# A change to a kernel

A Trainium2 kernel in Tile. Each change is traced through the code before it is run; then its result is given, and at the end why.

## The inputs

From the reference program:

~~~python
D_MODEL = 1024
BATCH = 1
SEQ = 256
DEPTH = 2
N_MIXERS = 2
HEAD_DIM = 64
FOX_HEADS = D_MODEL // HEAD_DIM
DIL_HEADS = D_MODEL // HEAD_DIM
DIL_CONFIGS = ((128, 1), (512, 4), (2048, 16))
N_DIL_GROUPS = len(DIL_CONFIGS)
ROPE_THETA = 500000.0
ROPE_DIM = HEAD_DIM // 4
D_FF = 2816
Q_BLOCK = 128
EPS = 1e-6
MACARON_WEIGHT = 0.5
N_SUBLAYERS = 3
N_FOX_LAYERS = (DEPTH + 1) // 2
N_DIL_LAYERS = DEPTH // 2
FOX_IN = 3 * FOX_HEADS * HEAD_DIM + FOX_HEADS
DIL_IN = N_DIL_GROUPS * 3 * DIL_HEADS * HEAD_DIM
kernel_name = "hybrid_fox_dilated_macaron_adaln"
_drawn_inputs = setup_inputs
def setup_inputs(seed: int = 0) -> dict:
    key = jax.random.key(seed)
    ks = jax.random.split(key, 20)
    D = D_MODEL
    nrm = jax.random.normal
    x = nrm(ks[0], (BATCH, SEQ, D), jnp.float32)
    c = nrm(ks[1], (BATCH, D), jnp.float32)
    offs = jax.random.randint(ks[2], (BATCH, 1), 0, 4096, dtype=jnp.int32)
    positions = (offs + jnp.arange(SEQ, dtype=jnp.int32)[None, :]).astype(jnp.int32)
    mod_w = nrm(ks[3], (DEPTH, D, N_SUBLAYERS * 3 * D), jnp.float32) * (0.5 * D ** -0.5)
    mod_b = nrm(ks[4], (DEPTH, N_SUBLAYERS * 3 * D), jnp.float32) * 0.01
    norm_g = 1.0 + 0.02 * nrm(ks[5], (DEPTH, N_SUBLAYERS, D), jnp.float32)
    ffn_w_gate = nrm(ks[6], (DEPTH, 2, D, D_FF), jnp.float32) * D ** -0.5
    ffn_w_up = nrm(ks[7], (DEPTH, 2, D, D_FF), jnp.float32) * D ** -0.5
    ffn_w_down = nrm(ks[8], (DEPTH, 2, D_FF, D), jnp.float32) * D_FF ** -0.5
    fox_w_in = nrm(ks[9], (N_FOX_LAYERS, D, FOX_IN), jnp.float32) * D ** -0.5
    fox_b_f = jax.random.uniform(ks[10], (N_FOX_LAYERS, FOX_HEADS), jnp.float32, 1.0, 6.0)
    fox_q_g = 1.0 + 0.02 * nrm(ks[11], (N_FOX_LAYERS, HEAD_DIM), jnp.float32)
    fox_k_g = 1.0 + 0.02 * nrm(ks[12], (N_FOX_LAYERS, HEAD_DIM), jnp.float32)
    fox_w_out = nrm(ks[13], (N_FOX_LAYERS, FOX_HEADS * HEAD_DIM, D), jnp.float32) * (FOX_HEADS * HEAD_DIM) ** -0.5
    dil_w_in = nrm(ks[14], (N_DIL_LAYERS, D, DIL_IN), jnp.float32) * D ** -0.5
    dil_q_g = 1.0 + 0.02 * nrm(ks[15], (N_DIL_LAYERS, N_DIL_GROUPS, HEAD_DIM), jnp.float32)
    dil_k_g = 1.0 + 0.02 * nrm(ks[16], (N_DIL_LAYERS, N_DIL_GROUPS, HEAD_DIM), jnp.float32)
    dil_w_out = nrm(ks[17], (N_DIL_LAYERS, DIL_HEADS * HEAD_DIM, D), jnp.float32) * (DIL_HEADS * HEAD_DIM) ** -0.5
    return {"x": x, "c": c, "positions": positions, "mod_w": mod_w, "mod_b": mod_b,
            "norm_g": norm_g, "ffn_w_gate": ffn_w_gate, "ffn_w_up": ffn_w_up,
            "ffn_w_down": ffn_w_down, "fox_w_in": fox_w_in, "fox_b_f": fox_b_f,
            "fox_q_g": fox_q_g, "fox_k_g": fox_k_g, "fox_w_out": fox_w_out,
            "dil_w_in": dil_w_in, "dil_q_g": dil_q_g, "dil_k_g": dil_k_g, "dil_w_out": dil_w_out}
def setup_inputs(seed=0):
    import zlib
    import numpy as np
    out = dict(_drawn_inputs(seed))
    spreads = {}
    factors = {'mod_b': 5.295,
     'norm_g': 8.0,
     'fox_q_g': 8.0,
     'fox_k_g': 8.0,
     'dil_q_g': 8.0,
     'dil_k_g': 8.0}
    for name, (base, spread) in spreads.items():
        noise = np.random.default_rng([zlib.crc32(name.encode()), seed]).standard_normal(out[name].shape)
        drawn = base * np.exp(spread * noise) if base else spread * noise
        out[name] = __import__('jax').numpy.asarray(drawn.astype(out[name].dtype))
    for name, factor in factors.items():
        out[name] = (out[name] * factor).astype(out[name].dtype)
    return out
~~~

## The kernel

This version passes the check below. Parts that the changes do not touch are left out, as marked.

~~~python
import heapq
from collections import deque
from contextlib import ExitStack
import concourse.bass as bass
import concourse.tile as tile
from concourse import mybir
from concourse._compat import with_exitstack
F32 = mybir.dt.float32
F32R = mybir.dt.float32r
I32 = mybir.dt.int32
BF16 = mybir.dt.bfloat16
AF = mybir.ActivationFunctionType
OP = mybir.AluOpType
AX = mybir.AxisListType
P = 128
D = 1024
S = 256
NT = S // P
KT = D // P
DFF = 2816
NF = DFF // P
H = 16
HD = 64
HG = 4
ROPE = 8
lo8, hi8 = slice(0, ROPE), slice(ROPE, 2 * ROPE)
OPEN_PE = 0
OPEN_GROUPS = (2, 2, 2, 1, 1)
OPEN_HEAD = 4
# ... lines 30 to 44 stand in the diff
LAG = 4
FIRST = 4
TURN1 = 3
PUMP_FFN = 50
PUMP_FOX = 32
PUMP_DIL = 70
MOD_DELAY = 4
ACT_DELAY = 3
NORM_FOX = 5
NORM_DIL = 9
RAWS = 4
AHEAD = 6
MAN = 0
RI_DELAY = 1
SLACK = 50000.0
AT_LEAST = 2
BEHIND = 2
SLIP = 1000.0
REL = 1
QUIET0 = 5
QUIET1 = 0
QUIETM = 8
HEAD_GAP = 2
MODS_A = ((0, 0, 2), (0, 1, 0), (0, 1, 1))
MODS_FOX = ((0, 1, 2), (0, 2, 0), (0, 2, 1))
MODS_B = ((0, 2, 2), (1, 0, 0), (1, 0, 1))
MODS_B2 = ((1, 0, 2), (1, 1, 0), (1, 1, 1))
MODS_DIL = ((1, 1, 2), (1, 2, 0), (1, 2, 1))
MODS_C = ((1, 2, 2),)
NG = H // HG
CUM = P
GW = HG * HD
DIL = ((128, 1), (512, 4), (2048, 16))
ND = len(DIL)
EPS = 1e-6
NEG = -1.0e30
BIG = 3.0e38
MAGIC = 12582912.0
# ... lines 83 to 88 left out
def trunk_kernel(ctx, tc, x_in, c_in, positions, mod_w, mod_b, norm_g, w_gate, w_up, w_down,
# ... lines 90 to 92 left out
    const = ctx.enter_context(tc.tile_pool(name="const", bufs=1))
    main = ctx.enter_context(tc.tile_pool(name="main", bufs=1))
# ... lines 95 to 97 left out
    ps = ctx.enter_context(tc.tile_pool(name="ps", bufs=1, space=bass.MemoryType.PSUM))
# ... lines 99 to 131 left out
    def block_bank():
        return ps.tile([P, 2, S], F32, tag="bank", bufs=8, name="block_bank")
    def bank4():
        return ps.tile([P, 4, P], F32, tag="bank", bufs=8, name="bank4")
# ... lines 136 to 158 left out
    ident = const.tile([P, P], F32, name="ident")
    nc.gpsimd.memset(ident, 0.0)
    nc.gpsimd.affine_select(out=ident, in_=ident, compare_op=OP.not_equal, fill=1.0, base=0,
                            pattern=[[-1, P]], channel_multiplier=1)
    ones = const.tile([P, P], F32R, name="ones")
    nc.gpsimd.memset(ones.bitcast(F32), 1.0)
    mhalf = const.tile([P, 8], F32, name="mhalf")
    nc.gpsimd.memset(mhalf, -0.5)
    x = []
    for t in range(NT):
        x.append(main.tile([P, D], F32, tag=f"x{t}", name=f"x{t}"))
    hTh = main.tile([P, NT, KT, P], F32R, name="hTh")
    hTl = main.tile([P, NT, KT, P], F32R, name="hTl")
    ccols = const.tile([P, 1, KT], F32, name="ccols")
    gbcol = const.tile([P, 3, KT], F32, name="gbcol")
    ccol, (g00, shift_b, scale_b) = ccols[:, 0, :], (gbcol[:, i, :] for i in range(3))
    quiet = [0, 0]
    class Weights:
        def __init__(self):
            self.plan, self.raws, self.parts, self.stamps = [], [], [], []
            self.loaded = self.hi = self.lo = self.used = self.live = 0
            self.started = False
        def load(self):
            if self.loaded < len(self.plan):
# ... lines 183 to 186 left out
                self.raws.append(raw)
# ... lines 188 to 192 left out
        def split_hi(self):
# ... lines 194 to 196 left out
            act.copy(wh, self.raws[self.hi])
            self.parts.append((wh, wl))
            self.stamps.append(now[0])
            self.hi += 1
            self.live += 1
        def split_lo(self):
            wh, wl = self.parts[self.lo]
            dve.tensor_sub(wl, self.raws[self.lo], wh.bitcast(F32))
# ... lines 205 to 227 left out
    class Mods:
        def __init__(self, order):
            self.steps = [(v, k) for v in order for k in range(KT)]
            self.loaded, self.done, self.open = 0, 0, 0
            self.raws, self.biases, self.dst = deque(), deque(), {}
# ... lines 233 to 244 left out
        def load(self):
            if self.loaded < len(self.steps):
# ... lines 247 to 250 left out
                self.raws.append(raw)
                self.loaded += 1
        def run(self):
            v, k = self.steps[self.done]
            l, s, j = v
            if k == 0:
                assert not self.open
                self.open += 1
                self.acc = main.tile([P, D], F32, tag="acc", bufs=1, name="acc")
            acc, raw = self.acc, self.raws.popleft()
            dve.scalar_tensor_tensor(acc, raw, ccol[:, k:k + 1], self.bias_tile if k == 0 else acc,
                                           op0=OP.mult, op1=OP.add)
# ... lines 263 to 273 left out
        def finish(self, v, acc):
            def hi():
# ... lines 276 to 280 left out
                act.copy(ah, acc)
                at(1, lambda: lo(ah, al))
            def lo(ah, al):
                dve.tensor_sub(al, acc, ah.bitcast(F32))
                for h in range(2):
                    sl = slice(h * 512, (h + 1) * 512)
                    at(MOD_DELAY, lambda sl=sl, h=h: spread(sl, ah[:, sl], al[:, sl], h))
            def spread(sl, ah, al, h):
                dst = mods[v]
                bp = bank()
                pe.matmul(bp, ones, ah, start=True, stop=False)
                pe.matmul(bp, ones, al, start=False, stop=True)
                if v[2] == 1:
                    dve.scalar_tensor_tensor(dst[:, sl], bp, 1.0, dst[:, sl], op0=OP.add, op1=OP.mult)
                elif v[2] == 2 and v[1] != 1:
                    act.activation(dst[:, sl], bp, AF.Copy, scale=0.5)
                else:
                    act.copy(dst[:, sl], bp)
# ... lines 299 to 320 left out
    def mm_blocks(o, k, wh, wl, first, last):
        for i in range(4):
            blk, out_i = slice(i * P, (i + 1) * P), o[i // 2][:, i % 2]
# ... lines 324 to 330 left out
    def square(t, h, ss):
        junk = main.tile([P, 512], BF16, tag="junk", bufs=2, name="junk")
        act.activation(junk, x[t][:, h * 512:(h + 1) * 512], AF.Square, scale=1.0 / 32.0,
                             accum_out=ss[:, h:h + 1])
    def rms_scale(ss):
        ms = main.tile([P, 1], F32, tag="msq", bufs=4, name="msq")
        dve.scalar_tensor_tensor(ms, ss[:, 0:1], EPS, ss[:, 1:2], op0=OP.add, op1=OP.add)
# ... lines 338 to 340 left out
    class Boundary:
# ... lines 342 to 347 left out
        def half(self, h):
            return slice(h * 512, (h + 1) * 512)
# ... lines 350 to 352 left out
        def add(self, h):
            t, sl = self.t, self.half(h)
            dve.tensor_add(x[t][:, sl], x[t][:, sl], self.g[h])
            if self.last:
                dst = out[0].rearrange("(j r) d -> r j d", r=NT)[t] if n_sub > 3 else out[0, t * P:(t + 1) * P, :]
                nc.sync.dma_start(dst[:, sl], x[t][:, sl])
            else:
                square(t, h, self.ss)
        def gain(self, h):
# ... lines 362 to 367 left out
        def scale(self, h):
            if not self.last:
                dve.scalar_tensor_tensor(self.u[h], self.u[h], self.rs, mods[self.next + (0,)][:, self.half(h)],
                                               op0=OP.mult, op1=OP.add)
        def turn(self, h, low=True):
            if self.last:
                return
            t, tp, ks = self.t, bank4(), slice(h * 4, (h + 1) * 4)
            for k in range(4):
                pe.transpose(tp[:, k, :], self.u[h][:, k * P:(k + 1) * P], ident)
            act.copy(hTh[:, t, ks, :], tp)
            self.low = lambda: dve.tensor_sub(hTl[:, t, ks, :], tp, hTh[:, t, ks, :].bitcast(F32))
            if low:
                self.low()
    def two_tiles(n, n_first, products, pump):
# ... lines 383 to 389 left out
        for i in range(n):
            ready.append(weights.need())
# ... lines 392 to 398 left out
    def plan_out(n_k, src):
        for k in range(n_k):
            weights.plan.append(([D], lambda raw, k=k: [(raw, src[k * P:(k + 1) * P, :])]))
    def out_phase(n_k, ah, al, l, s, pump, ready=None):
        ys = [[bank() for _ in range(2)] for _ in range(NT)]
        def products(k, w, t, halves=(0, 1)):
            while ready is not None and (k, t) not in ready:
                tick()
            for h in halves:
                sl = slice(h * 512, (h + 1) * 512)
# ... lines 409 to 413 left out
        def last_units(t, h):
            for i in range(LAG):
                if len(ws) <= i:
                    ws.append(weights.need())
# ... lines 418 to 424 left out
        b0.add(0)
        b0.gain(0)
# ... lines 427 to 429 left out
        b0.add(1)
        b0.gain(1)
        b0.root()
        b0.scale(0)
        b0.scale(1)
# ... lines 435 to 437 left out
        at(3, lambda: b1.add(0))
# ... lines 439 to 443 left out
        b1.add(1)
        b1.gain(0)
        b1.root()
        b0.last or b0.low()
        b1.gain(1)
        b1.scale(0)
        b1.scale(1)
        at(TURN1, lambda: b1.turn(0))
        at(TURN1 + 1, lambda: b1.turn(1))
    def plan_ffn(l, i, opened):
# ... lines 454 to 456 left out
        def tail():
            for u in range(KT // 2):
                weights.plan.append(([2, 512], lambda raw, u=u: [(raw[:, :, 0:256], rows(wg, u, 2560, 256)),
# ... lines 460 to 462 left out
        for c, (c0, src) in enumerate((c0, src) for c0 in range(0, 2560, 512) for src in (wg, wu)):
            if c >= opened:
                for u in range(KT // 2):
                    weights.plan.append(([2, 512], lambda raw, u=u, c0=c0, src=src: [(raw, rows(src, u, c0, 512))]))
# ... lines 467 to 469 left out
    def ffn(l, i, s, pool, n_first, new_mods, permute=False, opening=None):
# ... lines 471 to 496 left out
        def evacuate(dh, dl, src):
            act.copy(dh, src)
# ... lines 499 to 503 left out
        def combine_lead(t, sg, up):
            dve.tensor_mul(sg[:, 0:256], sg[:, 0:256], up)
            def turn():
                tp = bank4()
                for b in range(2):
                    pe.transpose(tp[:, b, :], sg[:, b * P:(b + 1) * P], ident)
                ks = slice(NF - 2, NF)
                if permute:
                    half = P // NT
                    src = tp[:, 0:2, :].rearrange("p b (j r) -> p r b j", r=NT)
                    dh, dl = (a[:, :, ks, t * half:(t + 1) * half] for a in (aTh, aTl))
                else:
                    src = tp[:, 0:2, :]
                    dh, dl = (a[:, t, ks, :] for a in (aTh, aTl))
# ... lines 518 to 538 left out
    def open_trunk(wg, wu, pool):
# ... lines 540 to 550 left out
        def columns(rows, n, cols):
            cps = bank()
            pe.transpose(cps[:, 0:n * KT], rows, ident[0:n * KT, 0:n * KT])
            dve.tensor_copy(cols.rearrange("p a k -> p (a k)"), cps[:, 0:n * KT])
# ... lines 555 to 558 left out
        for n in OPEN_GROUPS:
            groups.append((k0, n))
            k0 += n
        raws, ws = {}, {}
        uses = {}
        def normalize(t):
# ... lines 565 to 568 left out
            def half(h):
                xn = main.tile([P, 512], F32, tag="u", bufs=3, name="u")
                dve.tensor_scalar(xn, x[t][:, h * 512:(h + 1) * 512], rs, None, op0=OP.mult)
                tp = bank4()
                for k in range(4):
                    pe.transpose(tp[:, k, :], xn[:, k * P:(k + 1) * P], ident)
                act.copy(xT[:, t, h * 4:(h + 1) * 4, :], tp)
            return [lambda: half(0), lambda: half(1)]
        def load_mod(q, rows):
            k0, n = groups[q]
            for k in range(rows.start, rows.stop, 2):
                raw = pool.tile([P, 2, 2, 2 * P], F32, tag="oraw", bufs=8, name="oraw")
                for i in range(2):
                    one = raw[:, i, :, 0:n * P]
                    nc.sync.dma_start(one, dram(mod_w, (k + i) * P * 9 * D + k0 * P, [[9 * D, P], [D, 2], [1, n * P]]))
                    raws[q, k + i] = one
        def load_weights(q):
            k0, n = groups[q]
            for k in range(k0, k0 + n):
                rows = slice(k * P, (k + 1) * P)
                raw = rawp.tile([P, 2, 512], F32, tag="raw", bufs=RAWS, name="raw")
                nc.sync.dma_start(raw[:, 0], wg[rows, 0:512])
                nc.sync.dma_start(raw[:, 1], wu[rows, 0:512])
                ws[0, k] = raw
                if k % 2 == 0:
                    raw = rawp.tile([P, 2, 512], F32, tag="raw", bufs=RAWS, name="raw")
                    nc.sync.dma_start(raw, wg[k * P:(k + 2) * P, 512:1024].rearrange("(k p) n -> p k n", p=P))
                    ws[1, k] = raw
        def split(key):
            raw = ws[key]
            wh = wp.tile([P, 2, 512], F32R, tag="wh", name="wh")
            wl = wp.tile([P, 2, 512], F32R, tag="wl", name="wl")
            act.copy(wh, raw)
            dve.tensor_sub(wl, raw, wh.bitcast(F32))
            ws[key] = wh, wl
            uses[key] = 2
            weights.live += 1
        accs = {}
# ... lines 607 to 617 stand in the diff
        def modulate(q, between, meanwhile):
# ... lines 619 to 625 stand in the diff
                        pe.matmul(cp[:, n * j + i:n * j + i + 1], a[:, j, i * P:(i + 1) * P], c,
                                         start=m == 0, stop=m == len(terms) - 1)
            between()
            ks = slice(k0, k0 + n)
            sb = pool.tile([P, 2, 2], F32, tag="sb", bufs=4, name="sb")
            dve.scalar_tensor_tensor(sb[:, 1, 0:n], cp[:, n:2 * n], 1.0, scale_b[:, ks], op0=OP.add, op1=OP.add)
            dve.tensor_mul(sb[:, 1, 0:n], sb[:, 1, 0:n], g00[:, ks])
            dve.tensor_add(sb[:, 0, 0:n], cp[:, 0:n], shift_b[:, ks])
            hk = pool.tile([P, NT, 2, P], F32, tag="hk", bufs=2, name="hk")
            for i in range(n):
                dve.tensor_scalar(hk[:, :, i, :], xT[:, :, k0 + i], sb[:, 1, i:i + 1], sb[:, 0, i:i + 1],
                                        op0=OP.mult, op1=OP.add)
            for t in range(NT):
                opened[0] = act.copy(hTh[:, t, ks, :], hk[:, t, 0:n])
            meanwhile()
            for t in range(NT):
                opened[1] = dve.tensor_sub(hTl[:, t, ks, :], hk[:, t, 0:n], hTh[:, t, ks, :].bitcast(F32))
        def pieces(q):
            k0, n = groups[q]
            ks = range(k0, k0 + n)
            return [(0, k, i, i) for k in ks for i in range(2)] + [(1, k - k % 2, k % 2, 2) for k in ks]
        def products(piece):
            w, wk, i, o = piece
            wh, wl = ws[w, wk]
            k = wk + (i if w else 0)
            mm_blocks(outs[o], k, wh[:, i], wl[:, i], k == 0, k == KT - 1)
            uses[w, wk] -= 1
            if not uses[w, wk]:
                weights.release()
            tick()
        def keys(q):
            k0, n = groups[q]
            return [kw for k in range(k0, k0 + n) for kw in ([(0, k), (1, k)] if k % 2 == 0 else [(0, k)])]
        nq = len(groups)
        head, rest = range(0, OPEN_HEAD), range(OPEN_HEAD, KT - OPEN_PE)
        load_mod(0, range(KT))
        load_weights(0)
        halves = normalize(0) + normalize(1)
# ... lines 664 to 666 left out
        for q in range(nq):
            todo = keys(q)
# ... lines 669 to 681 left out
                split(todo.pop(0))
            if q + 1 < nq:
                reduce(q + 1, range(OPEN_MEAN, OPEN_HEAD))
            else:
                weights.start()
            for piece in backlog:
                products(piece)
            todo = pieces(q)
            cut = len(todo) if q == nq - 1 else max(0, len(todo) - OPEN_HOLD)
            for piece in todo[:cut]:
                products(piece)
            backlog = todo[cut:]
        return outs
    def causal(ap, nblk, base):
        nc.gpsimd.affine_select(out=ap, in_=ap, compare_op=OP.is_ge, fill=NEG, base=base,
                                pattern=[[-1, nblk * P]], channel_multiplier=1)
    def head_norm(o, pool, then):
        sq = pool.tile([P, 8, HD], F32, tag="sq", bufs=1, name="sq")
        act.activation(sq.rearrange("p a b -> p (a b)"), o, AF.Square, scale=0.125)
        ms = pool.tile([P, 8], F32, tag="hms", bufs=3, name="hms")
        dve.tensor_reduce(ms, sq, axis=AX.X, op=OP.add)
        nc.gpsimd.tensor_scalar(ms, ms, EPS, None, op0=OP.add)
        rs = pool.tile([P, 8], F32, tag="hrs", bufs=3, name="hrs")
        nc.gpsimd.tensor_tensor(rs, ms, mhalf, op=OP.pow)
        def scale():
            qn = pool.tile([P, 8, HD], F32, tag="qn", bufs=2, name="qn")
            dve.tensor_tensor(qn, o.rearrange("p (a b) -> p a b", b=HD),
                                    rs[:, :, None].to_broadcast([P, 8, HD]), op=OP.mult)
            then(qn)
        at(HEAD_GAP, scale)
    turned, keep = set(), []
    def head_transpose(qn, qT, kT, t, gain):
        turned.add((id(qT), t))
        keep.append(qT)
        tp = bank4()
        for b in range(4):
            pe.transpose(tp[:, b, :], qn[:, 2 * b:2 * b + 2, :].rearrange("p a b -> p (a b)"), ident)
# ... lines 719 to 724 stand in the diff
        sums = pool.tile([P, NT, HG], F32, tag="sums", bufs=2, name="sums")
        pts = {}
        def scores(i, t):
            n, m = mask(t)
            lg = bank()
            logits(i, t, lg)
            lo = pool.tile([P, 512], F32, tag="lo", bufs=LO_BUFS, name="lo")
            nm = pool.tile([P, 1], F32, tag="nm", bufs=4, name="nm")
            dve.tensor_tensor_reduce(out=lo[:, 0:n], in0=lg[:, 0:n], in1=m, scale=-1.0, scalar=BIG,
                                           op0=OP.add, op1=OP.min, accum_out=nm)
            act.activation(lo[:, 0:n], lo[:, 0:n], AF.Exp, bias=nm, scale=-1.0,
                                 accum_out=sums[:, t, i:i + 1])
            pts[i, t] = lo
        def turn(i, t):
            n, _ = mask(t)
            nb = n // P
            lo = pts[i, t]
            tp = bank4()
            for b in range(nb):
                pe.transpose(tp[:, b, :], lo[:, b * P:(b + 1) * P], ident)
            pt = pool.tile([P, 4, P], F32, tag="pt", bufs=4, name="pt")
            act.copy(pt[:, 0:nb, :], tp[:, 0:nb, :])
            pts[i, t] = pt
        def values(i, t):
            if ob[0] is None:
                ob[0] = ps.tile([P, HG // 2, NT, P], F32, tag="bank", bufs=8, name="obank")
            o = ob[0][(i % 2) * HD:(i % 2 + 1) * HD, i // 2, t, :]
            vb = vblk(i, t)
            for b, v in enumerate(vb):
                pe.matmul(o, v, pts[i, t][:, b, :], start=b == 0, stop=b == len(vb) - 1)
        def close():
            ri = pool.tile([P, NT, HG], F32, tag="ri", bufs=2, name="ri")
            dve.reciprocal(ri, sums)
            wide = pool.tile([P, NT, HG, HD], F32, tag="on", bufs=2, name="wide")
            act.copy(wide, ri[:, :, :, None].to_broadcast([P, NT, HG, HD]))
            at(RI_DELAY, lambda: normalize(wide))
        def normalize(wide):
            rb = ps.tile([P, HG // 2, NT, P], F32, tag="bank", bufs=8, name="rbank")
# ... lines 763 to 769 stand in the diff
            ks = slice(2 * g, 2 * g + 2)
            for t in range(NT):
                act.copy(oTh[t][:, ks, :], on[:, :, t, :])
                dve.tensor_sub(oTl[t][:, ks, :], on[:, :, t, :], oTh[t][:, ks, :].bitcast(F32))
                done.update(((2 * g, t), (2 * g + 1, t)))
        for s, (i, t) in enumerate(steps):
            base = first + s * gap
            at(base, lambda i=i, t=t: scores(i, t))
            at(base + delays[0], lambda i=i, t=t: turn(i, t))
            at(max(pv_first + s * gap, base + sum(delays)), lambda i=i, t=t: values(i, t))
        at(max(pv_first, first + sum(delays)) + (len(steps) - 1) * gap, close)
    def plan_in(w, cols, kk):
        def loads(raw, u):
            r, c = [], 0
            for c0, n in cols:
                r.append((raw[:, :, c:c + n], w[u * kk * P:(u + 1) * kk * P, c0:c0 + n].rearrange("(k p) n -> p k n", p=P)))
                c += n
            return r
        for u in range(KT // kk):
            weights.plan.append(([kk, sum(n for _, n in cols)], lambda raw, u=u: loads(raw, u)))
    def in_proj(width, kk, pump, n_first=0):
        o = [bank() for _ in range(NT)]
        def products(u, wt, t):
            for i in range(kk):
                k = u * kk + i
                mm3(o[t][:, 0:width], hTh[:, t, k, :], hTl[:, t, k, :], wt[0][:, i, :], wt[1][:, i, :],
                    k == 0, k == KT - 1)
        two_tiles(KT // kk, n_first, products, pump)
# ... lines 798 to 813 stand in the diff
        for r in (0, 2 * H):
            dve.tensor_copy(idr[r:r + H, :], ident[r:r + H, r:r + H])
        gcol = const.tile([P, 2], F32, name="fgcol")
        for i, gsrc in enumerate((fox_q_g, fox_k_g)):
            for r in range(2):
                nc.sync.dma_start(gcol[r * HD:(r + 1) * HD, i:i + 1], gsrc.rearrange("o d -> d o"))
        bf = const.tile([P, NT, H], F32, name="bf")
        for t in range(NT):
            nc.sync.dma_start(bf[:, t, :], dram(fox_b_f, 0, [[0, P], [1, H]]))
        yield
        gain = const.tile([P, 1], F32, name="fgain")
        dve.scalar_tensor_tensor(gain, gcol[:, 0:1], HD ** -0.5, gcol[:, 1:2], op0=OP.mult, op1=OP.mult)
        tabs["fox"] = masks, tri, neg1, idr, gain, bf
    def plan_fox():
        w = fox_w_in[0]
        for kind, g in FOX_ORDER:
            if kind == "v":
                plan_in(w, [(2 * D + g * GW, GW)] + ([(3 * D, H)] if g == 0 else []), 2 if g == 0 else 4)
            else:
                plan_in(w, [(g * GW, GW), (D + g * GW, GW)], 2)
        plan_out(KT, fox_w_out[0])
    def fox(l, pool, n_first):
        pump = Pump(MODS_FOX, PUMP_FOX)
        masks, tri, neg1, idr, gain, bf = tabs["fox"]
        done = set()
        oTh = [pool.tile([P, KT, P], F32R, tag=f"oTh{t}", name=f"oTh{t}") for t in range(NT)]
        oTl = [pool.tile([P, KT, P], F32R, tag=f"oTl{t}", name=f"oTl{t}") for t in range(NT)]
        fl = pool.tile([P, NT, CUM], F32, name="fl")
        nc.gpsimd.memset(fl, 0.0)
        ncum = pool.tile([CUM, S], F32R, name="ncum")
        def forget(v):
            z = pool.tile([P, NT, H], F32, name="fz")
            for t in range(NT):
                dve.tensor_add(z[:, t, :], v[t][:, GW:GW + H], bf[:, t, :])
            e = pool.tile([P, NT, H], F32, name="fe")
            dve.scalar_tensor_tensor(e, z, -1.0, z, op0=OP.mult, op1=OP.max)
            act.activation(e, e, AF.Exp, scale=-1.0)
            u = pool.tile([P, NT, H], F32, name="fu")
            ln = pool.tile([P, NT, H], F32, name="fln")
            d = pool.tile([P, NT, H], F32, name="fd")
            ru = pool.tile([P, NT, H], F32, name="fru")
            def log():
                dve.tensor_scalar(u, e, 1.0, None, op0=OP.add)
                act.activation(ln, u, AF.Ln)
                dve.scalar_tensor_tensor(d, u, -1.0, e, op0=OP.add, op1=OP.subtract)
                dve.reciprocal(ru, u)
                dve.tensor_mul(d, d, ru)
            def close():
                dve.tensor_sub(ln, d, ln)
                for r in (0, 2 * H):
                    dve.scalar_tensor_tensor(fl[:, :, r:r + H], z, 0.0, ln, op0=OP.min, op1=OP.add)
            at(2, log)
            at(4, close)
        def cumulate():
            for t in range(NT):
                cols = slice(t * P, (t + 1) * P)
                cp = bank()[0:CUM, 0:P]
                for b in range(t + 1):
                    pe.matmul(cp, fl[:, b, :], tri if b == t else neg1, start=b == 0, stop=b == t)
                act.copy(ncum[:, cols], cp)
                low = slice(2 * H, 3 * H)
                dve.tensor_sub(ncum[low, cols], cp[low, :], ncum[low, cols].bitcast(F32))
        def heads(g, qT, kT):
            def logits(i, t, lg):
                assert all((id(qT), q) in turned for q in range(t + 1))
                h = g * HG + i
                lo_p, pair, n = (i % 2) * HD, i // 2, (t + 1) * P
                pe.matmul(lg[:, 0:S], idr[:, h:h + 1].to_broadcast([CUM, P]), ncum, start=True, stop=False)
                pe.matmul(lg[:, 0:n], qT[lo_p:lo_p + HD, pair, t * P:(t + 1) * P],
                          kT[lo_p:lo_p + HD, pair, 0:n], start=False, stop=True)
            return (logits, lambda t: ((t + 1) * P, masks[t]),
                    lambda i, t: [vt[g][b][:, i * HD:(i + 1) * HD] for b in range(t + 1)])
        vt = {}
        qkT = {}
        def do_v(g):
            lead = n_first if FOX_ORDER[0] == ("v", g) else 0
            vp = in_proj(GW + (H if g == 0 else 0), 2 if g == 0 else 4, pump, lead)
            v = [pool.tile([P, GW], F32, tag=f"v{t}", bufs=3, name=f"v{t}") for t in range(NT)]
            for t in range(NT):
                act.copy(v[t], vp[t][:, 0:GW])
            if g == 0:
                forget(vp)
                at(CUM_DELAY, cumulate)
            vt[g] = v
        def do_qk(g):
            qk = in_proj(2 * GW, 2, pump, n_first if FOX_ORDER[0] == ("qk", g) else 0)
            qT = pool.tile([P, 2, S], F32, tag="qT", bufs=2, name="qT")
            kT = pool.tile([P, 2, S], F32, tag="kT", bufs=2, name="kT")
            for t in range(NT):
                head_norm(qk[t], pool, lambda qn, t=t: at(
                    NORM_FOX + t - HEAD_GAP, lambda: head_transpose(qn, qT, kT, t, gain)))
            qkT[g] = qT, kT
        def do_heads(g):
            attention(g, FOX_FIRST[g], 1, (T_FOX, PV_FOX), FOX_PV[g], *heads(g, *qkT[g]), oTh, oTl, done, pool)
        for kind, g in FOX_ORDER:
            if kind == "v":
                do_v(g)
            else:
                do_qk(g)
                do_heads(g)
        out_phase(KT, lambda t, k: oTh[t][:, k, :], lambda t, k: oTl[t][:, k, :], l, 1, pump, done)
    def rope_tables(pool, cpool):
        n8 = ROPE
        def tiny(name, dt=F32):
            return pool.tile([P, NT, n8], dt, name=name)
# ... lines 919 to 928 left out
        dve.tensor_tensor(ang, pf[:, :, None].to_broadcast([P, NT, n8]),
                                inv[:, None, :].to_broadcast([P, NT, n8]), op=OP.mult)
# ... lines 931 to 935 left out
        def wrap(v):
            dve.tensor_scalar(rnd, v, MAGIC, None, op0=OP.add)
            dve.tensor_scalar(rnd, rnd, MAGIC, None, op0=OP.subtract)
# ... lines 939 to 943 left out
        for cst in reversed(INV_2PI):
            for part in (al, ah.bitcast(F32)):
                o = turns if first else term
                dve.tensor_scalar(o, part, cst, None, op0=OP.mult)
                yield from wrap(o)
                if not first:
                    dve.tensor_add(turns, turns, term)
                    yield from wrap(turns)
                first = False
        res = []
        for name, shift in (("cos", 0.25), ("sin", 0.0)):
            a = tiny(name)
            dve.tensor_scalar(a, turns, shift, None, op0=OP.add)
            yield from wrap(a)
            dve.tensor_scalar(a, a, TWO_PI, PI_IN, op0=OP.mult, op1=OP.min)
            dve.tensor_scalar(a, a, -PI_IN, None, op0=OP.max)
            act.activation(a, a, AF.Sin)
            res.append(a)
            yield
        return res
    def dil_tables():
        pool = const
        gb = main.tile([P, 2, ND, HD], F32, tag="gy", bufs=2, name="gb")
        gcol = pool.tile([P, 2, ND], F32, name="gcol")
        for i, gsrc in enumerate((dil_q_g, dil_k_g)):
            nc.sync.dma_start(gb[:, i], dram(gsrc, 0, [[0, P], [HD, ND], [1, HD]]))
            for r in range(2):
                nc.sync.dma_start(gcol[r * HD:(r + 1) * HD, i, :], gsrc[0].rearrange("g d -> d g"))
        cos, sin = yield from rope_tables(pool, const)
        gain = pool.tile([P, ND], F32, name="gain")
        dve.scalar_tensor_tensor(gain, gcol[:, 0], HD ** -0.5, gcol[:, 1], op0=OP.mult, op1=OP.mult)
        for r in range(2):
            dve.memset(gain[r * HD:r * HD + 2 * ROPE, :], HD ** -0.5)
        ctab = pool.tile([P, NT, ND, 2, 2 * ROPE], F32, name="ctab")
        stab = pool.tile([P, NT, ND, 2, 2 * ROPE], F32, name="stab")
        for t in range(NT):
            for i in range(2):
                cb = cos[:, t, None, :].to_broadcast([P, ND, ROPE])
                sb = sin[:, t, None, :].to_broadcast([P, ND, ROPE])
                dve.tensor_tensor(ctab[:, t, :, i, lo8], gb[:, i, :, lo8], cb, op=OP.mult)
                dve.tensor_tensor(ctab[:, t, :, i, hi8], gb[:, i, :, hi8], cb, op=OP.mult)
                dve.scalar_tensor_tensor(stab[:, t, :, i, lo8], gb[:, i, :, hi8], -1.0, sb,
# ... lines 986 to 992 stand in the diff
            nc.gpsimd.iota(its[b], pattern=[[-1, P]], base=P, channel_multiplier=1)
        yield
        for b in range(2, 4):
            d = DIL[b - 1][1]
            assert d % NT == 0
            dve.tensor_scalar(its[b], its[b], d // NT - 1, None, op0=OP.bitwise_and)
            for t in range(NT):
                dve.tensor_scalar(masks[t][:, b, :], its[b], 0.0, NEG, op0=OP.not_equal, op1=OP.mult)
            yield
        for t in range(NT):
            m = masks[t]
            for b in range(4):
                window = DIL[max(b - 1, 0)][0]
                off = t - b if b < 2 else 0
                if b < 2:
                    nc.gpsimd.memset(m[:, b, :], 0.0)
                nc.gpsimd.affine_select(out=m[:, b, :], in_=m[:, b, :], compare_op=OP.is_ge, fill=NEG, base=off,
                                        pattern=[[-NT, P]], channel_multiplier=NT)
                if window < S:
                    nc.gpsimd.affine_select(out=m[:, b, :], in_=m[:, b, :], compare_op=OP.is_ge, fill=NEG,
                                            base=window - off, pattern=[[NT, P]], channel_multiplier=-NT)
        tabs["dil"] = masks, ctab, stab, gain
    def plan_dil():
        w = dil_w_in[0]
        def col(g, i, hg):
            return (g * 3 + i) * D + hg * GW
        for hg in range(NG):
            for g in range(ND):
                plan_in(w, [(col(g, 0, hg), GW), (col(g, 1, hg), GW)], 2)
            plan_in(w, [(col(0, 2, hg), GW), (col(1, 2, hg), GW)], 2)
            plan_in(w, [(col(2, 2, hg), GW)], 4)
        plan_out(KT, dil_w_out[0])
    def dilated(l, pool, n_first):
        pump = Pump(MODS_DIL, PUMP_DIL)
        masks, ctab, stab, gain = tabs["dil"]
        done = set()
        oTh = [pool.tile([P, KT, P], F32R, tag=f"oTh{t}", name=f"oTh{t}") for t in range(NT)]
# ... lines 1030 to 1037 stand in the diff
            dve.tensor_tensor(a, q4[:, :, :, both], tab(ctab, both, 2 * ROPE), op=OP.mult)
            dve.tensor_tensor(b[:, :, :, lo8], q4[:, :, :, hi8], tab(stab, lo8, ROPE), op=OP.mult)
            dve.tensor_tensor(b[:, :, :, hi8], q4[:, :, :, lo8], tab(stab, hi8, ROPE), op=OP.mult)
            dve.tensor_tensor(q4[:, :, :, both], a, b, op=OP.add)
        def heads(qTs, kTs, vs):
            def logits(i, t, lg):
# ... lines 1044 to 1052 stand in the diff
            def vblk(i, t):
                hs = slice(i * HD, (i + 1) * HD)
                return [vs[0][0][:, hs], vs[1][0][:, hs], vs[t][1][:, hs], vs[t][2][:, hs]]
            return logits, lambda t: (4 * P, masks[t].rearrange("p b n -> p (b n)")), vblk
        for hg in range(NG):
            last = hg == NG - 1
# ... lines 1059 to 1071 stand in the diff
            vs = [[] for _ in range(NT)]
            attention(hg, DIL_FIRST, 1 if last else 2, (T_DIL, PV_DIL), DIL_PV, *heads(qTs, kTs, vs), oTh, oTl, done, pool)
            vp = in_proj(2 * GW, 2, pump)
            for t in range(NT):
                v = pool.tile([P, 2, GW], F32, tag=f"v{t}", bufs=1, name=f"v{t}")
                act.copy(v.rearrange("p g n -> p (g n)"), vp[t])
                vs[t] += [v[:, 0, :], v[:, 1, :]]
            vp = in_proj(GW, 4, pump)
            for t in range(NT):
                v = pool.tile([P, GW], F32, tag=f"w{t}", bufs=1, name=f"w{t}")
                act.copy(v, vp[t][:, 0:GW])
                vs[t].append(v)
        out_phase(KT, lambda t, k: oTh[t][:, k, :], lambda t, k: oTl[t][:, k, :], l, 1, pump, done)
    def permute_tokens():
        half = P // NT
        spill = dp.tile([S, D], F32, name="spill")
        for t in range(NT):
            nc.sync.dma_start(spill[t * P:(t + 1) * P, :], x[t])
        def reload():
            for r in range(NT):
                x[r] = main.tile([P, D], F32, tag=f"x{r}", name=f"xp{r}")
                nc.sync.dma_start(x[r], spill.rearrange("(j r) d -> r j d", r=NT)[r])
        at(4, reload)
    tabs = {}
    plan_ffn(0, 0, 3)
    plan_fox()
    plan_ffn(0, 1, 0)
    plan_ffn(1, 0, 0)
    plan_dil()
    plan_ffn(1, 1, 0)
    with tc.tile_pool(name="open", bufs=1) as op, in_order():
        opening = open_trunk(w_gate[0, 0], w_up[0, 0], op)
    with tc.tile_pool(name="ffnA", bufs=1) as fp, in_order(MAN & 1):
        vectors.start()
        spread_out(12, fox_tables())
        ffn(0, 0, 0, fp, 0, MODS_A, opening=opening)
    if n_sub == 1:
        return
    with tc.tile_pool(name="fox", bufs=1) as ap, in_order(MAN & 4):
# ... lines 1111 to 1113 left out
    with tc.tile_pool(name="ffnB", bufs=1) as fp, in_order(MAN & 2):
# ... lines 1115 to 1122 left out
    with tc.tile_pool(name="dil", bufs=1) as ap, in_order(MAN & 8):
# ... lines 1124 to 1126 left out
    with tc.tile_pool(name="ffnC", bufs=1) as fp, in_order(MAN & 2):
# ... lines 1128 to 1131 left out
_OUTS = [((1, S, D), 'float32')]
def build(inputs, **kw):
# ... lines 1134 to 1137 left out
    for name in _INS:
        a = _np.ascontiguousarray(inputs[name])
        arrays[f"in_{name}_dram"] = a
        args.append(nc.dram_tensor(f"in_{name}_dram", a.shape, mybir.dt.from_np(a.dtype), kind="ExternalInput").ap())
    for i, (shape, dtype) in enumerate(_OUTS):
        dt = mybir.dt.from_np(_np.dtype(dtype))
        args.append(nc.dram_tensor(f"out_{i}_dram", shape, dt, kind="ExternalOutput").ap())
# ... lines 1145 to 1152 left out
~~~

## The check

Each version is built for the chip and then run in the instruction-level simulator with its race detector on. The run must end, and the outputs must be finite and agree with the reference within bounds. A version can fail by a data race, a semaphore race, a deadlock, NaN or inf, wrong values, a read of memory that it has not written, or a refusal by the build. The simulator fills memory that was never written with NaN and refuses most reads of bytes that still belong to an earlier tile. Tile gives a tile its slot at its first write; tiles of one tag take their slots in the order in which the code first writes them, while other ready work may be reordered; a deadlock over slots is found when the kernel is built.

## Change 1, to the kernel above

~~~diff
--- before.py
+++ after.py
@@ -30,15 +30,16 @@
 OPEN_SPLIT = 2
 OPEN_MEAN = 2
 OPEN_HOLD = 2
+OPEN_ACCS = 2
 LO_BUFS = 2
 T_FOX = 3
 T_DIL = 3
 PV_FOX = 2
 PV_DIL = 2
-FOX_FIRST = (7, 7, 7, 7)
+FOX_FIRST = (18, 7, 7, 9)
 FOX_PV = (0, 0, 14, 0)
-CUM_DELAY = 9
-FOX_ORDER = (("v", 0), ("qk", 0), ("qk", 1), ("v", 1), ("qk", 2), ("qk", 3), ("v", 2), ("v", 3))
+CUM_DELAY = 12
+FOX_ORDER = (("qk", 0), ("v", 0), ("v", 1), ("qk", 1), ("qk", 2), ("qk", 3), ("v", 2), ("v", 3))
 DIL_FIRST = 12
 DIL_PV = 20
 WBUFS = 7
@@ -607,11 +608,11 @@
         def reduce(q, rows, extra=()):
             n = groups[q][1]
             for k in rows:
-                if k < 2:
+                if k < OPEN_ACCS:
                     accs[q, k] = pool.tile([P, 2, 2 * P], F32, tag=f"cacc{k}", bufs=2, name=f"cacc{k}")[:, :, 0:n * P]
                     dve.tensor_scalar(accs[q, k], raws[q, k], ccol[:, k:k + 1], None, op0=OP.mult)
                 else:
-                    dve.scalar_tensor_tensor(accs[q, k % 2], raws[q, k], ccol[:, k:k + 1], accs[q, k % 2],
+                    dve.scalar_tensor_tensor(accs[q, k % OPEN_ACCS], raws[q, k], ccol[:, k:k + 1], accs[q, k % OPEN_ACCS],
                                                    op0=OP.mult, op1=OP.add)
                 if extra:
                     extra.pop(0)()
@@ -619,7 +620,7 @@
             k0, n = groups[q]
             cp = bank()
             terms = [(raws[q, k], ccol[:, k:k + 1]) for k in range(KT - OPEN_PE, KT)]
-            terms += [(accs[q, i], ones.bitcast(F32)[:, 0:1]) for i in range(2)]
+            terms += [(accs[q, i], ones.bitcast(F32)[:, 0:1]) for i in range(OPEN_ACCS)]
             for j in range(2):
                 for i in range(n):
                     for m, (a, c) in enumerate(terms):
@@ -719,6 +720,22 @@
         tok = slice(t * P, (t + 1) * P)
         dve.tensor_scalar(qT[:, :, tok], tp[:, 0:2, :], gain, None, op0=OP.mult)
         act.copy(kT[:, :, tok], tp[:, 2:4, :])
+    def head_stack(qn, qs, ks, kl, t, gain):
+        turned.add((id(qs), t))
+        keep.append(qs)
+        tp = bank4()
+        for b in range(4):
+            pe.transpose(tp[:, b, :], qn[:, 2 * b:2 * b + 2, :].rearrange("p a b -> p (a b)"), ident)
+        tok = slice(t * P, (t + 1) * P)
+        for e in range(2):
+            own, other = (slice(r * HD, (r + 1) * HD) for r in (e, 1 - e))
+            q, k = tp[own, 0:2, :], tp[own, 2:4, :]
+            qh, kh = qs[own, e, :, tok], ks[own, e, :, tok]
+            act.activation(qh, q, AF.Copy, scale=gain[own])
+            act.copy(kh, k)
+            dve.scalar_tensor_tensor(qs[other, e, :, tok], q, gain[own], qh.bitcast(F32), op0=OP.mult, op1=OP.subtract)
+            dve.tensor_sub(kl[own, :, tok], k, kh.bitcast(F32))
+            act.copy(ks[other, e, :, tok], k)
     def attention(g, first, gap, delays, pv_first, logits, mask, vblk, oTh, oTl, done, pool):
         steps = [(i, t) for i in range(HG) for t in range(NT)]
         ob = [None] * NT
@@ -763,7 +780,7 @@
             for pair in range(HG // 2):
                 for t in range(NT):
                     cols = wide[:, t, 2 * pair:2 * pair + 2, :].rearrange("p a b -> p (a b)")
-                    pe.matmul(rb[:, pair, t, :], cols, ident, start=True, stop=True)
+                    pe.transpose(rb[:, pair, t, :], cols, ident)
             on = pool.tile([P, HG // 2, NT, P], F32, tag="on", bufs=2, name="on")
             act.copy(on, rb)
             dve.tensor_mul(on, ob[0], on)
@@ -798,16 +815,16 @@
         return o
     def fox_tables():
         masks = []
+        tables = [const.tile([P, 4, P], F32, tag=f"table{t}", name=f"table{t}") for t in range(NT)]
         for t in range(NT):
-            m = const.tile([P, (t + 1) * P], F32, name=f"fmask{t}")
+            m = tables[t][:, 0:t + 1].rearrange("p b n -> p (b n)")
             nc.gpsimd.memset(m, 0.0)
             causal(m, t + 1, t * P)
             masks.append(m)
-        tri = const.tile([P, P], F32, name="tri")
+        tri, neg1 = tables[1][:, 2], tables[1][:, 3]
         nc.gpsimd.memset(tri, -1.0)
         nc.gpsimd.affine_select(out=tri, in_=tri, compare_op=OP.is_ge, fill=0.0, base=0,
                                 pattern=[[1, P]], channel_multiplier=-1)
-        neg1 = const.tile([P, P], F32, name="neg1")
         nc.gpsimd.memset(neg1, -1.0)
         idr = const.tile([CUM, H], F32R, name="idr")
         nc.gpsimd.memset(idr.bitcast(F32), 0.0)
@@ -986,7 +1003,7 @@
                                                op0=OP.mult, op1=OP.mult)
                 dve.tensor_tensor(stab[:, t, :, i, hi8], gb[:, i, :, lo8], sb, op=OP.mult)
                 yield
-        masks = [pool.tile([P, 4, P], F32, name=f"dmask{t}") for t in range(NT)]
+        masks = [pool.tile([P, 4, P], F32, tag=f"table{t}", name=f"table{t}") for t in range(NT)]
         its = {}
         for b in range(2, 4):
             its[b] = main.tile([P, P], I32, tag="junk", bufs=2, name="mi")
@@ -1030,8 +1047,8 @@
         oTl = [pool.tile([P, KT, P], F32R, tag=f"oTl{t}", name=f"oTl{t}") for t in range(NT)]
         def rope(qn, t, g):
             q4 = qn.rearrange("p (i h) d -> p i h d", i=2)
-            a = pool.tile([P, 2, HG, 2 * ROPE], F32, tag="ra", bufs=2, name="ra")
-            b = pool.tile([P, 2, HG, 2 * ROPE], F32, tag="rb", bufs=2, name="rb")
+            a = pool.tile([P, 2, HG, 2 * ROPE], F32, tag="ra", bufs=1, name="ra")
+            b = pool.tile([P, 2, HG, 2 * ROPE], F32, tag="rb", bufs=1, name="rb")
             def tab(tb, sl, n):
                 return tb[:, t, g, :, None, sl].to_broadcast([P, 2, HG, n])
             both = slice(0, 2 * ROPE)
@@ -1044,9 +1061,14 @@
                 assert all((id(q), r) in turned for q in qTs for r in range(NT))
                 lo_p, pair = (i % 2) * HD, i // 2
                 c = 0
-                for g in range(ND):
-                    keys = slice(0, S) if g == 0 else slice(t * P, (t + 1) * P)
-                    n = keys.stop - keys.start
+                qs, ks, kl = qTs[0], *kTs[0]
+                e, tok, own = i % 2, slice(t * P, (t + 1) * P), slice(lo_p, lo_p + HD)
+                pe.matmul(lg[:, 0:S], qs[:, e, pair, tok], ks[:, e, pair, :], start=True, stop=False)
+                pe.matmul(lg[:, 0:S], qs[own, e, pair, tok], kl[own, pair, :], start=False, stop=True)
+                c = S
+                for g in range(1, ND):
+                    keys = slice(t * P, (t + 1) * P)
+                    n = P
                     pe.matmul(lg[:, c:c + n], qTs[g][lo_p:lo_p + HD, pair, t * P:(t + 1) * P],
                                      kTs[g][lo_p:lo_p + HD, pair, keys], start=True, stop=True)
                     c += n
@@ -1059,13 +1081,19 @@
             qTs, kTs = [], []
             for g in range(ND):
                 qk = in_proj(2 * GW, 2, pump, n_first if hg == 0 and g == 0 else 0)
-                qT = pool.tile([P, 2, S], F32, tag=f"qT{g}", bufs=1, name=f"qT{g}")
-                kT = pool.tile([P, 2, S], F32, tag=f"kT{g}", bufs=1, name=f"kT{g}")
+                if g == 0:
+                    qT = pool.tile([P, 2, 2, S], F32R, tag="qs", name="qs")
+                    kT = (pool.tile([P, 2, 2, S], F32R, tag="ks", name="ks"),
+                          pool.tile([P, 2, S], F32R, tag="kl", name="kl"))
+                else:
+                    qT = pool.tile([P, 2, S], F32, tag=f"qT{g}", bufs=1, name=f"qT{g}")
+                    kT = pool.tile([P, 2, S], F32, tag=f"kT{g}", bufs=1, name=f"kT{g}")
                 for t in range(NT):
                     def then(qn, t=t, g=g, qT=qT, kT=kT):
                         rope(qn, t, g)
                         at(NORM_DIL + t - HEAD_GAP,
-                           lambda: head_transpose(qn, qT, kT, t, gain[:, g:g + 1]))
+                           lambda: head_transpose(qn, qT, kT, t, gain[:, g:g + 1]) if g else
+                           head_stack(qn, qT, *kT, t, gain[:, 0:1]))
                     head_norm(qk[t], pool, then)
                 qTs.append(qT)
                 kTs.append(kT)
~~~

### Trace

1. The hunks in order.
 - Constants: `OPEN_ACCS = 2` is new. `FOX_FIRST` becomes (18, 7, 7, 9), `CUM_DELAY` goes from 9 to 12, and `FOX_ORDER` starts with `("qk", 0), ("v", 0), ("v", 1), ("qk", 1)`.
 - `reduce` and `modulate`: the literal 2 becomes `OPEN_ACCS` (tags `cacc0`, `cacc1`).
 - `head_stack`: new; writes `qs`, `ks`, `kl` from one PSUM bank.
 - `normalize(wide)`: an identity matmul becomes `pe.transpose` into `rb`.
 - `fox_tables`: masks, `tri` and `neg1` become slices of `table0`/`table1` in `const`.
 - `dil_tables`: masks use the same tags.
 - `rope`: `ra`, `rb` drop to one buffer.
 - Dilated `logits`: group 0 becomes two accumulating F32R matmuls.
 - Dilated loop: group 0 gets tiles `qs`, `ks`, `kl` and calls `head_stack`.

2. `OPEN_ACCS`. With 2, `k < OPEN_ACCS`, `k % OPEN_ACCS` and `range(OPEN_ACCS)` give the old values for k = 0, 1, 2, 7. Nothing changes.

3. `head_stack` operands. For e = 0, own = 0:64 and other = 64:128; for e = 1 they swap.
 - `q = tp[own, 0:2, :]` is [64, 2, 128], and so is `qs[own, e, :, tok]`.
 - The `scalar_tensor_tensor` has one PSUM tensor input, one SBUF input and a [64, 1] scalar, so the Trainium skill's limit of one PSUM tensor input to VectorE holds.
 - All inputs start in one quadrant; only the output starts in another, which is not the hang case with two SBUF inputs.
 - Writes go to SBUF, and partitions come from dim 0.

4. The arithmetic. Rows own of `qs` hold qh and rows other hold ql = q·gain − qh; `ks` holds kh in both halves. The 128-row matmul gives (qh + ql)·kh, and the 64-row matmul adds qh·kl. Only ql·kl is lost.
 - Head i = 3 gives e = 1, pair = 1, own = 64:128, matching where head 3 sits in `tp[:, 1]`.
 - Are all 256 columns of `ks` and `kl` written before t = 0 reads `0:S`? The assert over `turned` for r in both tiles requires both `head_stack` calls first. Closed.

5. Group bits in `lg`. The first matmul has `start=True`, the second `start=False`, both on columns 0:256. The later `start=True` matmuls at 256 and 384 clear bits, not data, and nothing accumulates on 0:256 afterwards. Closed.

6. `normalize(wide)`. The transpose is fp32 into an F32 PSUM tile, [128, 128] in and out, the same value as the product with the identity. Closed.

7. Tables. `table1` is 4·128·4 = 2 KiB: mask in blocks 0 and 1, `tri` in 2, `neg1` in 3. `table0` uses block 0. Each slice is written by memset before use. With one buffer, `dmask` must be first written after the fox reads; the calls that start `dil_tables` are left out.
 - Space in the dilated phase: −2.5 KiB (const), −1 KiB (`ra`, `rb`), −4 KiB (`qT0`, `kT0`), +10 KiB (`qs`, `ks`, `kl`), so +2.5 KiB net. The total cannot be formed.

8. `FOX_ORDER`. `plan_fox` and `fox` walk the same list, so weights stay matched, and the lead passes to `("qk", 0)`. `do_qk` now calls `do_heads(0)` before `do_v(0)`. Two things must exist before the deferred work: `vt[0]` for `values` and `ncum` for `logits`. The writer of `ncum` is `cumulate`, queued by `at(CUM_DELAY, cumulate)` at the end of `do_v(0)`.

9. How many ticks does a projection take? The body of `two_tiles` is left out, so the count is inferred.
 - In `open_trunk`, `products(piece)` ends with `tick()`. One tick per (unit, tile) product gives 8 ticks for `kk` = 2 and 4 for `kk` = 4.
 - Old order, g = 2: `qk 3` (8) then `v 2` (4) set `vt[2]` at tick 12. The default value time is 7 + 3 + 2 = 12, and exactly this group has `FOX_PV` 14 while the others have 0.
 - Dilated: `v{t}` has one buffer. Values run from 20 to 34 with gap 2; the next `v` copy comes at 12 + 24 + 8 = 44. `qT0` is read until 26 and rewritten at 12 + 8 + 9 = 29.
 - With one tick per unit those buffers would be rewritten at 22 and 19, before their last readers are issued. The per-product count fits.

10. The new fox schedule, tick 0 at the end of `qk 0`:
 - `head_transpose` runs at 5 and 6, and `scores(0, 0)` is queued at 18.
 - `v 0` has `kk` = 2: four units by two tiles, so it ends at 8; `vt[0]` is set, `log` at 10, `close` at 12.
 - `cumulate` is at 8 + 12 = 20.
 - `v 1` ends at 12 and `qk 1` at 20, with scores at 27.
 So `scores(0, 0)` at 18 and `scores(0, 1)` at 19 issue `pe.matmul(lg[:, 0:S], idr..., ncum, start=True, ...)` before `cumulate` issues `act.copy(ncum[:, cols], cp)`.

11. Does something else hold the scores back? The assert in fox `logits` checks only `turned` for `qT`, true since tick 6. `ncum` has no memset; its only writers are in `cumulate`. Tile orders a read after writes traced earlier, and here the write is traced later, so no dependency supplies the data.
 - In the old order the same sum was 9 against 8 + 7 = 15, so the write came first. With `CUM_DELAY` left at 9 the new order would give 17 against 18.

12. How firm is this? If `v 0` took five ticks or fewer, `cumulate` would come at 17 or earlier and the order would hold. Step 9 speaks against that, but the deciding lines of `two_tiles`, `at` and `tick` are left out.

13. Other fox places. `values` for g = 0 start at 23, after `vt[0]` at 8. `qT` has two buffers: the third is written at 28 + 5 = 33, after g = 0's last scores at 25. `v` has three: `v 3` is copied at 44, after g = 0's last values at 30. g = 2 values start at 28 + 14 = 42, after `v 2` at 40. These close.

14. Weighing. The dilated stacking, transpose and slicing hold up. The fault that stands is the read of `ncum` at tick 18 before its first write at tick 20, an unwritten tile on every schedule if the inferred tick count is right. The space total and the start of `dil_tables` remain unseen and rank below it. The forecast is a read of memory never written, with real doubt left by the hidden tick code.

Verdict before the run: it reads memory that it has not written, or goes out of bounds (chance of passing: 42 in 100).

### Result

The version read memory that it had not written, or went out of bounds.

~~~text
RuntimeError: Attempt to read data for sbuf tensor ncum_2429 (id: 365) accessed memory that's potentially conflicting with
  - aTh_783 (line 473, id: 130)
~~~

## Trying a fix

Step 10 found this: `ncum_2429` is read before `cumulate` writes it, and the bytes still belong to `aTh_783`. `cumulate` must come after `close` yet before tick 18. Shortening `CUM_DELAY` does that; a later `FOX_FIRST[0]` would push group 0's scores into group 1's.

~~~diff
--- before.py
+++ after.py
@@ -39,5 +39,5 @@
 FOX_FIRST = (18, 7, 7, 9)
 FOX_PV = (0, 0, 14, 0)
-CUM_DELAY = 12
+CUM_DELAY = 7
 FOX_ORDER = (("qk", 0), ("v", 0), ("v", 1), ("qk", 1), ("qk", 2), ("qk", 3), ("v", 2), ("v", 3))
 DIL_FIRST = 12
~~~

By the inferred count `v 0` ends at tick 8, `close` fills `fl` at 12, `cumulate` runs at 15 and the first scores at 18. Both orders hold, with three ticks to spare on each side. The PSUM banks of `cumulate` are taken a little earlier, inside `qk 1`, and are freed by a copy and a subtraction that wait on nothing later. A second fault could still show. Chance of passing: 85 in 100.

The patched version passed the check.

The run confirms that a shorter `CUM_DELAY` cures the fault; the patched version was not run on a chip. It gives up the change's 12 and, against the kernel's 9, two ticks between `close` and `cumulate`. Of the three ticks "on each side", those between `close` and `cumulate` are the difference of the delays 4 and 7, whatever `v 0` takes; those before the first scores rest on the eight ticks inferred for `v 0`, and the pass does not measure them. The assert in fox `logits` still looks only at `turned`, and could be widened to cover `ncum`.

## Why change 1 failed

Tile derives its dependencies from the instructions as traced, so a write traced later cannot feed an earlier read. The order of the traced lines has to supply it, and here only the tick numbers set that order.

Before the change, `("v", 0)` stood first in `FOX_ORDER`, and by the inferred count `cumulate` ran six ticks ahead of the first scores, at 9 against 15.

A chip would be harmed as well (not run): by the code, the matmul would take leftover bytes of an earlier tile as the cumulated forget terms of those scores.

The trace in hindsight. The forecast of the trace was right. Steps 10 and 11 decided it; step 11 also named the constant to turn, with "17 against 18" for a delay of 9. The patched version goes lower, to 15 against 18 by the same count.

The tick counts of steps 9, 10 and 13 rested on the left-out `two_tiles`, `at` and `tick`. The failure speaks against step 12's "five ticks or fewer", and the pass with 7 agrees with eight ticks without proving that number.

Step 7 left the space total and the first write of the new dilated masks open; the patched version keeps both as in change 1 and passed, so neither is a fault in that build.

One sentence of step 8 is false: `do_qk` does not call `do_heads(0)`. The loop over `FOX_ORDER` calls `do_qk(g)` and then `do_heads(g)`; the order before `do_v(0)` is as the step says.

To carry over. When a Tile kernel issues work through tick delays and a change reorders phases, recompute, for each reader or writer that moved, the ticks of the writes that the read needs; all of them must be traced before the read, and an assert on another tile's readiness does not cover them.
